# A change to a kernel

A Trainium2 kernel in raw Bass. Each change is traced through the code before it is run; then its result is given, and at the end why.

## The inputs

From the reference program:

~~~python
D_MODEL = 1024
BATCH = 1
SEQ = 256
DEPTH = 2
BRANCH_W = 512
N_BRANCH = 3
CONV_K = 3
POOL_WINDOWS = (2, 4, 8, 16)
N_POOL_GROUPS = 4
POOL_GROUP_W = BRANCH_W // N_POOL_GROUPS
N_HEADS = 8
N_KV_HEADS = 2
HEAD_DIM = 64
KV_W = N_KV_HEADS * HEAD_DIM
WINDOW = 128
BLOCK = 128
ROPE_THETA = 10000.0
NEG_INF = -1e30
D_FF = 3584
N_EXPERTS = 8
TOP_K = 2
D_FF_EXPERT = 1792
PLE_DIM = 256
EPS = 1e-6
OFF_CONV_C = BRANCH_W
OFF_CONV_U = 2 * BRANCH_W
OFF_POOL = 3 * BRANCH_W
OFF_Q = OFF_POOL + BRANCH_W
OFF_K = OFF_Q + N_HEADS * HEAD_DIM
OFF_V = OFF_K + KV_W
OFF_GATE = OFF_V + KV_W
D_IN = OFF_GATE + N_BRANCH * D_MODEL
kernel_name = 'hybrid_conv_pool_swa_moe_trunk'
_drawn_inputs = setup_inputs
def setup_inputs(seed: int = 0) -> dict:
    key = jax.random.key(seed)
    ks = jax.random.split(key, 24)
    def nrm(k, shape, scale):
        return jax.random.normal(k, shape, jnp.float32) * scale
    def gain(k, shape):
        return 1.0 + 0.01 * jax.random.normal(k, shape, jnp.float32)
    n_dense = (DEPTH + 1) // 2
    n_moe = DEPTH // 2
    return {
        'x': nrm(ks[0], (BATCH, SEQ, D_MODEL), 1.0),
        'p': nrm(ks[1], (DEPTH, BATCH, SEQ, PLE_DIM), 1.0),
        'positions': jnp.broadcast_to(jnp.arange(SEQ, dtype=jnp.int32), (BATCH, SEQ)),
        'norm_mix_g': gain(ks[2], (DEPTH, D_MODEL)),
        'w_in': nrm(ks[3], (DEPTH, D_MODEL, D_IN), D_MODEL ** -0.5),
        'conv_w': nrm(ks[4], (DEPTH, CONV_K, BRANCH_W), CONV_K ** -0.5),
        'pool_w': nrm(ks[5], (DEPTH, N_POOL_GROUPS, POOL_GROUP_W, POOL_GROUP_W), POOL_GROUP_W ** -0.5),
        'pool_scale': 1.0 + 0.1 * jax.random.normal(ks[6], (DEPTH, BRANCH_W), jnp.float32),
        'attn_sinks': nrm(ks[7], (DEPTH, N_HEADS), 1.0),
        'w_branch': nrm(ks[8], (DEPTH, N_BRANCH, BRANCH_W, D_MODEL), BRANCH_W ** -0.5),
        'w_out': nrm(ks[9], (DEPTH, D_MODEL, D_MODEL), D_MODEL ** -0.5),
        'norm_ffn_g': gain(ks[10], (DEPTH, D_MODEL)),
        'ffn_w_gu': nrm(ks[11], (n_dense, D_MODEL, 2 * D_FF), D_MODEL ** -0.5),
        'ffn_w_down': nrm(ks[12], (n_dense, D_FF, D_MODEL), D_FF ** -0.5),
        'moe_router': nrm(ks[13], (n_moe, D_MODEL, N_EXPERTS), D_MODEL ** -0.5),
        'moe_w_gu': nrm(ks[14], (n_moe, N_EXPERTS, D_MODEL, 2 * D_FF_EXPERT), D_MODEL ** -0.5),
        'moe_w_down': nrm(ks[15], (n_moe, N_EXPERTS, D_FF_EXPERT, D_MODEL), D_FF_EXPERT ** -0.5),
        'norm_ple_g': gain(ks[16], (DEPTH, D_MODEL)),
        'ple_w_proj': nrm(ks[17], (DEPTH, PLE_DIM, D_MODEL), PLE_DIM ** -0.5),
        'ple_w_gate': nrm(ks[18], (DEPTH, D_MODEL, D_MODEL), D_MODEL ** -0.5),
        'final_norm_g': gain(ks[19], (D_MODEL,)),
    }
def setup_inputs(seed=0):
    import zlib
    import numpy as np
    out = dict(_drawn_inputs(seed))
    spreads = {}
    factors = {'norm_mix_g': 2.716,
     'attn_sinks': 19.205,
     'norm_ffn_g': 13.046,
     'norm_ple_g': 200.0,
     'final_norm_g': 182.558,
     'p': 3.937,
     'ple_w_proj': 3.944,
     'ple_w_gate': 5.795}
    for name, (base, spread) in spreads.items():
        noise = np.random.default_rng([zlib.crc32(name.encode()), seed]).standard_normal(out[name].shape)
        drawn = base * np.exp(spread * noise) if base else spread * noise
        out[name] = __import__('jax').numpy.asarray(drawn.astype(out[name].dtype))
    for name, factor in factors.items():
        out[name] = (out[name] * factor).astype(out[name].dtype)
    return out
~~~

## The kernel

This version passes the check below. Parts that the changes do not touch are left out, as marked.

~~~python
from contextlib import ExitStack
import numpy as np
import concourse.bass as bass
from concourse import mybir
F32 = mybir.dt.float32
F32R = mybir.dt.float32r
I32 = mybir.dt.int32
U32 = mybir.dt.uint32
ALU = mybir.AluOpType
ACT = mybir.ActivationFunctionType
AX = mybir.AxisListType
P = 128
D = 1024
SEQ = 256
NB = SEQ // P
KD = D // P
DEPTH = 2
BW = 512
CH = BW // P
# ... lines 20 to 22 left out
EXPERTS = 8
# ... lines 24 to 33 left out
CHAN_BANKS = (4, 5, 6, 7, 2, 3, 4, 5)
POOL_EVAC = 1
OUT_BANKS = (2, 0)
# ... lines 37 to 42 stand in the diff
T_OUT = T_GATE + 18
T_FFN = [T_OUT + 4, T_OUT + 5]
T_PROJ = [T_FFN[0] + 6 * (D_FF // 512), T_OUT + 4]
# ... lines 46 to 60 left out
EXPERT_TILES = (("gate", 0, 0), ("gate", 0, 1), ("up", 0, 0), ("up", 0, 1),
                ("gate", 1, 0), ("gate", 1, 1), ("up", 1, 0), ("up", 1, 1), ("down", 0, 0), ("down", 0, 1),
                ("gate", 2, 0), ("gate", 2, 1), ("up", 2, 0), ("up", 2, 1), ("down", 1, 0), ("down", 1, 1),
                ("both", 3, 0), ("both", 3, 1), ("down", 2, 0), ("down", 2, 1), ("down", 3, 0))
# ... lines 65 to 75 left out
def turn_bank(n, blk, half):
    if n == 7:
        return 4 + 2 * half + blk
    return (6 + blk, OUT_BANKS[blk])[half] if n == 2 else (6, 4)[half] + blk
def trunk(nc, x, p, positions, norm_mix_g, w_in, conv_w, pool_w, pool_scale, attn_sinks, w_branch,
# ... lines 81 to 83 left out
    with ctx:
        def sb(name, shape, dt=F32):
            return ctx.enter_context(nc.sbuf_tensor(name, shape, dt))
        def sem(name):
            return ctx.enter_context(nc.semaphore(name))
        raw = sb("raw", [P, RAW, TILE])
        split = sb("split", [P, SPLIT, 2, TILE], F32R)
        X = sb("X", [P, NB, D])
# ... lines 92 to 94 left out
        hT = sb("hT", [P, 2, KD, SEQ], F32R)
        br = sb("br", [P, 6, CH * SEQ], F32R)
# ... lines 97 to 104 left out
        prT = sb("prT", [P, 4, P])
# ... lines 106 to 115 left out
        ident = sb("ident", [P, P])
        below = sb("below", [P, P])
        ones = sb("ones", [P, P])
        slot_row = sb("slot_row", [P, P])
# ... lines 120 to 136 left out
        logit = sb("logit", [P, NB, EXPERTS])
        top = sb("top", [P, NB, 8])
        topi = sb("topi", [P, NB, 8], U32)
        topf = sb("topf", [P, NB, 8])
        hot = sb("hot", [P, NB, 2, EXPERTS])
        wts = sb("wts", [P, NB, 4])
        comb = sb("comb", [P, NB, 1])
        sel = sb("sel", [P, NB, EXPERTS])
# ... lines 145 to 147 left out
        more_i = sb("more_i", [P, 1], I32)
        G = sb("G", [P, NB, P], F32R)
        GT = sb("GT", [P, SEQ], F32R)
# ... lines 151 to 157 stand in the diff
        pick_w = sb("pick_w", [P, 2, NB, 2])
        y_rows = nc.dram_tensor("y_rows", [SEQ, D], F32, kind="Internal").ap()
        ye_rows = [None, nc.dram_tensor("ye_rows1", [(EXPERTS - 1) * P, D], F32, kind="Internal").ap(),
# ... lines 161 to 165 left out
        vpad = M[:, 0:2, :].rearrange("p b n -> p (b n)")[:, 0:CH * (SEQ + 2)].rearrange(
            "p (c n) -> p c n", c=CH)
        cacc = [M[:, 0:2, :].rearrange("p b n -> p (b n)")[:, 1536:2048].rearrange("p (c n) -> p c n", c=2),
# ... lines 169 to 174 stand in the diff
        aT_moe = hTf[:, 2 * D:2 * D + 1024].rearrange("p (s k n) -> p s k n", s=2, k=4)
        aT_tail = hTf[:, 3 * D:3 * D + 512].rearrange("p (s k n) -> p s k n", s=2, k=2)
        rows_in, rows_out = Y[:, 0, :], Y[:, 1, :]
        brf = br[:, :, :].rearrange("p r n -> p (r n)")
        spare = [qT[:, :, :].rearrange("p c n -> p (c n)"), kT[:, :, :, :].rearrange("p h s n -> p (h s n)")]
        aT_dense = brf[:, 0:4096].rearrange("p (u s k n) -> p u s k n", u=2, s=2, k=4)
        ps = ctx.enter_context(nc.psum_tensor("ps", [P, 8, 512], F32))
# ... lines 182 to 197 left out
        turned, hT_hi, hT_lo = sem("turned"), sem("hT_hi"), sem("hT_lo")
# ... lines 199 to 212 left out
        out_done, x_out = sem("out_done"), sem("x_out")
# ... lines 214 to 220 left out
        aT_lo = [sem(f"aT_lo{i}") for i in range(3)]
        x_ffn = sem("x_ffn")
        x_moe, x_more = sem("x_moe"), sem("x_more")
# ... lines 224 to 229 stand in the diff
        route_done = [None] + [sem(f"route_done{i}") for i in (1, 2)]
        slots_ready = [None] + [sem(f"slots_ready{i}") for i in (1, 2)]
        rows_landed = [None] + [sem(f"rows_landed{i}") for i in (1, 2)]
# ... lines 233 to 248 left out
        def buffer(t, s):
            at = t - LAYER_T0[1]
            if 0 <= at < EXTRA and at % (SPLIT + 1) == 0:
                return br[:, 2 * s:2 * s + 2, :].rearrange("p r n -> p (r n)")
# ... lines 253 to 265 left out
        def wait_half(eng, b, nh, signal, n0, t, i=0, per=0):
# ... lines 267 to 282 left out
        def _(sp):
# ... lines 284 to 316 left out
            for b in range(NB):
                sp.dma_start(X[:, b, :], x[0, b * P:(b + 1) * P, :]).then_inc(x_in[b], 16)
# ... lines 319 to 372 left out
        def _(pool):
            pool.memset(ones[:, :], 1.0).then_inc(consts, 1)
            pool.memset(power[:, :], -0.5).then_inc(consts, 1)
            pool.memset(ident[:, :], 0.0).then_inc(cstep, 1)
            pool.memset(below[:, :], 1.0).then_inc(cstep, 1)
# ... lines 378 to 391 left out
            pool.affine_select(out=mask[:, :], in_=mask[:, :], compare_op=ALU.is_gt, fill=NEG,
                               base=0, pattern=[[1, SEQ]], channel_multiplier=-1).then_inc(cstep, 1)
            pool.wait_ge(cstep, 4)
            pool.affine_select(out=mask[:, :], in_=mask[:, :], compare_op=ALU.is_ge, fill=NEG,
                               base=P, pattern=[[-1, SEQ]], channel_multiplier=1).then_inc(consts, 1)
# ... lines 397 to 412 left out
            def rms(n):
                for b in range(NB):
                    pool.wait_ge(ms_ready, 2 * (NB * n + b + 1))
                    if n == 0:
                        pool.tensor_scalar(rstd[:, b:b + 1], ms[:, b, 0:1], EPS, None, ALU.add).then_inc(ms_plus, 1)
# ... lines 418 to 436 left out
            def chain(ins):
                done[0] += 1
                ins.then_inc(pool_step, 1)
                pool.wait_ge(pool_step, done[0])
# ... lines 441 to 489 left out
            for l in range(DEPTH):
                for n in range(3):
                    if l and n == 2:
                        pool.wait_ge(y_stored, 16 * NB)
                        pool.wait_ge(turned, 28)
# ... lines 495 to 509 left out
        def _(act):
            def split_hi(t, i=0, per=0, stream=1):
# ... lines 512 to 516 left out
                act.activation(buffer(t, 0), raw[:, t % RAW, :], ACT.Copy).then_inc(hi, 1)
            def turn_hi(n, places=None):
                for at, (b, half) in enumerate(turn_order(n)):
                    if places is None or at in places:
                        act.wait_ge(turned, 4 * n + at + 1)
# ... lines 522 to 527 stand in the diff
                                         scale=g_col[:, 2 * i + k:2 * i + k + 1])
                ins.then_inc(signal, 1)
            def split_gate_hi(i):
# ... lines 531 to 536 left out
            def mean_square(b, nh, ready, count, into=None):
                act.wait_ge(ready, count)
                act.activation(Y[:, b, cols(nh)] if into is None else into, X[:, b, cols(nh)], ACT.Square, scale=D ** -0.5,
                               accum_out=ms[:, b, nh:nh + 1]).then_inc(ms_ready, 1)
            def weight_exp():
                act.wait_ge(sel_ready, 3)
# ... lines 543 to 546 left out
            def store_y(b):
                act.wait_ge(y_ready, 2 * (NB * 4 + b + 1))
                act.dma_start(y_rows[b * P:(b + 1) * P, :], Y[:, b, :]).then_inc(y_stored, 16)
# ... lines 550 to 589 left out
            def expert(s, t0, i, last):
                used = STREAMS[s][3]
                for j in range(BODY_TILES):
# ... lines 593 to 608 left out
                    if j == AT_LAST:
                        act.wait_ge(a_turned[s], LAST_F + 1 + i * (LAST_F + 1))
                        act.activation(aT_tail[:, 0], ps[:, 7, 0:SEQ].rearrange("p (k n) -> p k n", k=2),
                                       ACT.Copy).then_inc(aT_hi[s], 1)
                        if not last:
                            gather_hi(s, 1, 2 + i * 2)
                    if last and s == 1 and j == AT_SILU[1]:
                        act.wait_ge(gT_turned, 1)
                        act.activation(GT[:, :], ps[:, 7, 0:SEQ], ACT.Copy).then_inc(gT_ready, 1)
                for nh in range(2):
# ... lines 619 to 622 left out
                    if last and s == 1:
                        act.activation(ye[:, 0, cols(nh)], ps[:, nh, :], ACT.Copy).then_inc(ye_hi, 1)
                    else:
                        act.wait_ge(rows_free[s], 1 + i)
                        act.activation(rows_out[:, cols(nh)], ps[:, nh, :], ACT.Copy).then_inc(down_free[s], 1)
# ... lines 628 to 669 left out
            for l in range(DEPTH):
# ... lines 671 to 680 left out
                for b in range(NB):
                    wait_product(act, b, NB - 1, kv_done, l + 1, t0 + 2)
                    act.activation(v_sb[:, b, :], ps[:, 2 + b, P:2 * P], ACT.Copy).then_inc(v_ready, 1)
# ... lines 684 to 705 left out
                for c in range(6):
                    for step in range(3):
# ... lines 708 to 718 left out
                        if at == 17:
                            turn_hi(4 * l + 1, (0, 1))
# ... lines 721 to 728 left out
                        if at == ATT_OUT:
                            act.wait_ge(att_done, l + 1)
                            for h in range(2):
                                act.activation(brv[:, 4, 2 * h:2 * h + 2, :],
                                               ps[:, 2 + h, :].rearrange("p (c n) -> p c n", c=2), ACT.Copy
                                               ).then_inc(att_hi, 1)
                if l == 0:
                    act.wait_ge(router_lo, 1)
                    act.activation(router_split[:, :, 0], router_sb[:, :, :], ACT.Copy).then_inc(router_hi, 1)
                split_hi(t0 + T_OUT + 2)
                turn_hi(4 * l + 1, (2, 3))
                split_hi(t0 + T_OUT + 3)
                for nh in range(2):
                    mean_square(0, nh, x_out, 4 * l + nh + 1)
# ... lines 743 to 759 stand in the diff
                u = t0 + T_PLE[l]
                if l:
# ... lines 762 to 769 left out
                if l == 0:
                    for nh in range(2):
                        mean_square(1, nh, x_ffn, nh + 3)
# ... lines 773 to 775 left out
                turn_hi(4 * l + 3, (0, 1))
# ... lines 777 to 780 left out
                turn_hi(4 * l + 3, (2, 3))
# ... lines 782 to 817 left out
        def _(dve):
            done = [0]
            def chain(ins):
                done[0] += 1
                ins.then_inc(dve_step, 1)
                dve.wait_ge(dve_step, done[0])
# ... lines 824 to 828 left out
            def gate_lo(t, signal, i):
                for k in range(2):
                    ins = dve.scalar_tensor_tensor(out=slot(t, 1, D)[:, k, :], in0=raw_slot(t, D)[:, k, :],
                                                   scalar=g_col[:, 2 * i + k:2 * i + k + 1],
                                                   in1=slot(t, 0, D)[:, k, :].bitcast(F32),
                                                   op0=ALU.mult, op1=ALU.subtract)
# ... lines 835 to 839 left out
            def norm(n, b):
                dve.wait_ge(g_in, 16 * n)
                dve.wait_ge(rstd_ready, NB * n + b + 1)
                for nh in range(2):
                    dve.scalar_tensor_tensor(out=Y[:, b, cols(nh)], in0=X[:, b, cols(nh)],
                                             scalar=rstd[:, b:b + 1], in1=g_row[:, cols(nh)],
                                             op0=ALU.mult, op1=ALU.mult).then_inc(y_ready, 1)
            def turn_lo(n, places=None):
                for at, (b, half) in enumerate(turn_order(n)):
                    if places is None or at in places:
                        dve.wait_ge(hT_hi, 4 * n + at + 1)
                        ks = slice(4 * half, 4 * half + 4)
                        dve.tensor_tensor(hT[:, 1, ks, b * P:(b + 1) * P],
# ... lines 853 to 858 stand in the diff
                                  pT[:, 0].bitcast(F32), ALU.subtract).then_inc(pT_lo, 1)
            def add_half_to_x(b, nh, bank, signal):
                dve.tensor_tensor(X[:, b, cols(nh)], ps[:, bank, :], X[:, b, cols(nh)], ALU.add
                                  ).then_inc(signal, 1)
            def rotate(src, dst, nh, b, nth):
# ... lines 864 to 869 left out
                for s in range(2):
                    cosb = cos1[:, b, :].unsqueeze(1).broadcast_to([P, nh, HALF])
                    sinb = sin2[:, b, s, :].unsqueeze(1).broadcast_to([P, nh, HALF])
# ... lines 873 to 875 left out
                for d in dst:
                    ins = dve.tensor_tensor(d, t1.rearrange("p h s d -> p h (s d)"),
                                            t2.rearrange("p h s d -> p h (s d)"), ALU.add)
# ... lines 879 to 883 left out
            def mask_scores(l, u):
# ... lines 885 to 892 left out
                for h in range(nh):
                    ins = dve.scalar_tensor_tensor(out=s3[:, h, :], in0=ps[:, 6, h * n:(h + 1) * n],
                                                   scalar=HD ** -0.5, in1=mask[:, SEQ - n:SEQ],
                                                   op0=ALU.mult, op1=ALU.add)
                chain(ins)
                chain(dve.tensor_reduce(mx[:, 0:nh], s3, AX.X, ALU.max))
                chain(dve.tensor_tensor(mx[:, 0:nh], mx[:, 0:nh], sinks_sb[:, h0:h0 + nh], ALU.max))
                dve.tensor_scalar(nmx[:, u % 2, 0:nh], mx[:, 0:nh], -1.0, None, ALU.mult)
                dve.tensor_tensor(esk[:, u % 2, 0:nh], sinks_sb[:, h0:h0 + nh], mx[:, 0:nh], ALU.subtract
                                  ).then_inc(masked, 1)
            def scale_probs(l, u):
                nh = 4 if u < 2 else 2
                dve.wait_ge(exped, 6 * l + u + 1)
                chain(dve.tensor_tensor(rden[:, 0:nh], den[:, u % 2, 0:nh], esk[:, u % 2, 0:nh], ALU.add))
# ... lines 907 to 911 left out
            def build_g():
                for b in range(NB):
                    ins = dve.tensor_scalar(G[:, b, :], slot_row[:, :], rank[:, b:b + 1], None, ALU.is_equal)
                ins.then_inc(g_ready, 1)
# ... lines 916 to 924 stand in the diff
                dve.wait_ge(xe_hi[s], n + half + 1)
                ks = slice(4 * half, 4 * half + 4)
                dve.tensor_tensor(xe[:, 1, ks, :], ps[:, 2 + half, :].rearrange("p (k n) -> p k n", k=4),
                                  xe[:, 0, ks, :].bitcast(F32), ALU.subtract).then_inc(xe_lo[s], 1)
            def dense(t0):
                for j in range(DENSE_N):
                    for f in range(DENSE_F):
# ... lines 932 to 937 left out
                        if j == turn_tile(f) + 1:
                            for b in range(NB):
                                dve.wait_ge(aT_hi[0], NB * f + b + 1)
                                dve.tensor_tensor(aT_dense[:, f % 2, 1, :, tokens(b)],
                                                  ps[:, 6 + b, :].rearrange("p (k n) -> p k n", k=4),
                                                  aT_dense[:, f % 2, 0, :, tokens(b)].bitcast(F32), ALU.subtract
# ... lines 944 to 952 left out
            def add_pick(s, n):
                b, k = n // 2, n % 2
                dve.wait_ge(picks_in[n % 2], 16 * (2 * (s - 1) + n // 2 + 1))
                dve.scalar_tensor_tensor(out=X[:, b, :], in0=Y[:, n % 2, :],
                                         scalar=pick_w[:, s - 1, b, k:k + 1], in1=X[:, b, :],
                                         op0=ALU.mult, op1=ALU.add).then_inc(picks_used, 1)
                dve.wait_ge(picks_used, 4 * (s - 1) + n + 1)
            def expert(s, t0, i, last):
                used = STREAMS[s][3]
                for j in range(BODY_TILES):
# ... lines 963 to 976 left out
                    if j in AT_EVICT:
                        dve.wait_ge(aT_hi[s], AT_EVICT.index(j) + 1 + i * (LAST_F + 1))
                        dve.tensor_tensor(aT_moe[:, 1], ps[:, 6, :].rearrange("p (k n) -> p k n", k=4),
                                          aT_moe[:, 0].bitcast(F32), ALU.subtract).then_inc(aT_lo[s], 1)
# ... lines 981 to 990 left out
                    if j == AT_LAST:
                        dve.wait_ge(aT_hi[s], LAST_F + 1 + i * (LAST_F + 1))
                        dve.tensor_tensor(aT_tail[:, 1], ps[:, 7, 0:SEQ].rearrange("p (k n) -> p k n", k=2),
                                          aT_tail[:, 0].bitcast(F32), ALU.subtract).then_inc(aT_lo[s], 1)
# ... lines 995 to 998 left out
                if last and s == 1:
                    for nh in range(2):
                        dve.wait_ge(ye_hi, nh + 1)
                        dve.tensor_tensor(ye[:, 1, cols(nh)], ps[:, nh, :], ye[:, 0, cols(nh)].bitcast(F32),
                                          ALU.subtract).then_inc(ye_lo, 1)
            def token_weights():
# ... lines 1005 to 1009 left out
                for b in range(NB):
                    chain(dve.tensor_scalar(comb[:, b, 0:1], hot[:, b, 0, last:], wts[:, b, 2:3], None, ALU.mult))
                    chain(dve.scalar_tensor_tensor(out=comb[:, b, 0:1], in0=hot[:, b, 1, last:],
                                                   scalar=wts[:, b, 3:4], in1=comb[:, b, 0:1],
                                                   op0=ALU.mult, op1=ALU.add))
            place, first, second, row = place2[:, 0], pick[:, 1], pick[:, 2], pick[:, 3]
            def token_rows():
                chain(dve.tensor_scalar(place2[:, 1], place, -float(P), None, ALU.add))
                chain(dve.scalar_tensor_tensor(out=row, in0=topf[:, :, 0:2], scalar=float(P), in1=place,
                                               op0=ALU.mult, op1=ALU.add))
                chain(dve.tensor_scalar(second, place, float(P), None, ALU.is_ge))
                chain(dve.tensor_scalar(first, second, -1.0, 1.0, ALU.mult, ALU.add))
                chain(dve.tensor_tensor(pick[:, 4], first, hot[:, :, :, EXPERTS - 1], ALU.mult))
                chain(dve.tensor_tensor(first, first, pick[:, 4], ALU.subtract))
            def token_picks():
                for i, mine in enumerate((first, second)):
                    if i:
                        chain(dve.tensor_scalar(row, row, -float(P), None, ALU.add))
                    chain(dve.tensor_tensor(pick[:, 5], row, mine, ALU.mult))
                    chain(dve.tensor_copy(pick_row[:, i], pick[:, 5]))
                    ins = dve.tensor_tensor(pick_w[:, i], wts[:, :, 2:4], mine, ALU.mult)
                chain(ins)
                dve.sem_inc(picked, 2)
# ... lines 1033 to 1038 stand in the diff
                for half in range(2):
                    gather_lo(s, half, 0)
                if s == 1:
# ... lines 1042 to 1050 left out
            def add_last(b, nh):
                dve.wait_ge(scattered, 2 * nh + b + 1)
                dve.scalar_tensor_tensor(
                    out=X[:, b, cols(nh)], in0=ps[:, SCATTER_BANKS[b] + nh, :],
                    scalar=comb[:, b, 0:1], in1=X[:, b, cols(nh)], op0=ALU.mult, op1=ALU.add
# ... lines 1056 to 1077 left out
            def piece_lo(k):
# ... lines 1079 to 1083 left out
                dve.tensor_tensor(split[:, 0, 1, cs], raw[:, 0, cs], split[:, 0, 0, cs].bitcast(F32),
                                  ALU.subtract).then_inc(first_lo if k < PIECES - 1 else lo_ready, 1)
# ... lines 1086 to 1124 left out
            for l in range(DEPTH):
# ... lines 1126 to 1144 left out
                for j in range(8):
# ... lines 1146 to 1157 left out
                    if j in (6, 7):
# ... lines 1159 to 1164 left out
                        dve.tensor_tensor(brv[:, 1, cs, :], ctmp, brv[:, 0, cs, :].bitcast(F32),
                                          ALU.subtract).then_inc(conv_lo, 1)
# ... lines 1167 to 1214 left out
                if l == 0:
                    dve.tensor_tensor(router_sb[:, :, :], router_sb[:, :, :],
                                      g_router[:, :].unsqueeze(2).broadcast_to([P, KD, EXPERTS]), ALU.mult
                                      ).then_inc(router_lo, 1)
                    dve.wait_ge(router_hi, 1)
                    dve.tensor_tensor(router_split[:, :, 1], router_sb[:, :, :],
                                      router_split[:, :, 0].bitcast(F32), ALU.subtract).then_inc(router_lo, 1)
                split_lo(t0 + T_OUT + 2)
                turn_lo(4 * l + 1, (2, 3))
                split_lo(t0 + T_OUT + 3)
                for nh in range(2):
                    wait_half(dve, 0, nh, out_done, 3 * l, t0 + T_OUT + 3)
                    add_half_to_x(0, nh, OUT_BANKS[0] + nh, x_out)
                norm(3 * l + 1, 0)
                split_lo(t0 + T_OUT + 4)
                if l == 0:
                    turn_lo(2, (0, 1))
                for nh in range(2):
                    if l:
                        turn_lo(6, (nh,))
                    wait_half(dve, 1, nh, out_done, 3 * l, t0 + T_OUT + 3)
                    add_half_to_x(1, nh, OUT_BANKS[1] + nh, x_out)
# ... lines 1237 to 1267 stand in the diff
                        ins = dve.tensor_tensor(nth[:, b], hot[:, b],
                                                earlier[:, b].unsqueeze(1).broadcast_to([P, 2, EXPERTS]), ALU.mult)
# ... lines 1270 to 1278 stand in the diff
                    dve.tensor_copy(more_i[:, :], most[:, 1:2]).then_inc(routed, 1)
                    split_lo(t0 + T_OUT + 5)
                    split_lo(t0 + T_OUT + 6)
# ... lines 1282 to 1292 left out
                    turn_lo(7, (0,))
                    add_last(1, 1)
                    turn_lo(7, (1,))
                    split_gate_lo(1)
                    turn_lo(7, (2, 3))
                    dve.wait_ge(x_moe, 2 * NB)
                if l == 0:
                    norm(2, 1)
                    turn_lo(3)
# ... lines 1302 to 1339 left out
        def _(pe):
# ... lines 1341 to 1348 left out
            def turn(n, src, ready, places=None):
                for at, (b, half) in enumerate(turn_order(n)):
                    if places is None or at in places:
                        pe.wait_ge(*ready(b, half))
                        for k in range(4):
                            ins = pe.transpose(ps[:, turn_bank(n, b, half), k * P:(k + 1) * P],
                                               src[:, b, (4 * half + k) * P:(4 * half + k + 1) * P],
                                               ident[:, :])
                        ins.then_inc(turned, 1)
# ... lines 1358 to 1366 left out
            def idle_work(count, bank, lhs=below, rhs=ident):
                for _ in range(count):
                    pe.matmul(ps[:, bank, 0:P], lhs[:, :], rhs[:, :], start=True, stop=True)
# ... lines 1370 to 1443 left out
            def first_gate(t0):
                for b in range(NB):
                    for half in range(2):
                        pe.wait_ge(hT_lo, 8 + 2 * b + half + 1)
# ... lines 1448 to 1475 left out
            def dense(t0):
                first_gate(t0)
                for j, (kind, f, part) in enumerate(DENSE_TILES):
# ... lines 1479 to 1495 left out
                    elif kind != "down":
                        for b in range(NB):
# ... lines 1498 to 1501 left out
                            for k in range(4):
                                ins = product(ps[:, (4 if kind == "gate" else 6) + b, :],
                                              pair(hT, 4 * part + k, tokens(b)), tile_pair(t, 512, k, slice(0, 512)),
# ... lines 1505 to 1510 left out
                            turn_dense(n)
            def lists(s):
# ... lines 1513 to 1519 stand in the diff
                pe.wait_ge(rows_landed[s], n)
                for k in range(KD):
                    ins = pe.transpose(ps[:, 2 + k // 4, k % 4 * P:(k % 4 + 1) * P],
                                       rows_in[:, k * P:(k + 1) * P], ident[:, :])
                    if k % 4 == 3:
                        ins.then_inc(gathered[s], 1)
            def turn_act(s, f, i, last):
# ... lines 1527 to 1529 left out
                for k in range(4 if f < LAST_F else 2):
                    ins = pe.transpose(ps[:, 6 if f < LAST_F else 7, k * P:(k + 1) * P],
                                       tmp[:, k * P:(k + 1) * P], ident[:, :])
                ins.then_inc(a_turned[s], 1)
            def expert(s, t0, i, last):
                _, _, lo, used = STREAMS[s]
                for j, (kind, f, part) in enumerate(EXPERT_TILES):
# ... lines 1537 to 1565 left out
                    if j == AT_ROUTE and last and s == 1:
                        pe.wait_ge(g_ready, 1)
                        for b in range(NB):
                            ins = pe.transpose(ps[:, 7, tokens(b)], G[:, b, :].bitcast(F32), ident[:, :])
# ... lines 1570 to 1573 left out
                        turn_rows(s, 32 + i * 16)
            def scatter(b, nh):
                for k in range(2):
# ... lines 1577 to 1585 stand in the diff
                                        router_split[:, k].rearrange("p s e -> p (s e)"),
                                        start=k + s == 0, stop=k + s == KD)
                if half:
                    ins.then_inc(logit_done, 1)
            def experts(s, t0):
                if s == 2:
                    lists(2)
# ... lines 1593 to 1598 left out
            def proj_part(b, nh):
                t = LAYER_T0[1] + T_PROJ[1]
                if b + nh == 0:
                    pe.wait_ge(lo_ready, t + 1)
                if nh == 0:
                    pe.wait_ge(x_out, 4 + 2 * (b + 1))
                for k in range(2):
                    ins = product(ps[:, PROJ_BANKS[1][b] + nh, :], pair(pT, k, tokens(b)),
                                  tile_pair(t, D, k, slice(nh * 512, (nh + 1) * 512)), k == 0, k == 1)
                ins.then_inc(tile_used if b and nh else proj_done, 1)
# ... lines 1609 to 1628 left out
            for l in range(DEPTH):
                t0 = LAYER_T0[l]
                for b, i in ((0, 0), (0, 1), (1, 0), (1, 1)) if l else ((0, 0), (1, 0), (0, 1), (1, 1)):
# ... lines 1632 to 1634 left out
                    pe.wait_ge(hT_lo, 16 * l + 2 * b + i + 1 if l else 2 * i + b + 1)
# ... lines 1636 to 1690 left out
                for c in range(6):
                    r, nh = c // 2, c % 2
                    for step in range(3):
# ... lines 1694 to 1708 left out
                        else:
# ... lines 1710 to 1713 left out
                            for b in range(NB):
                                if c:
                                    pe.wait_ge(merged, 12 * l + NB * (c - 1) + b + 1)
                                for k in range(CH):
                                    lh = [brv[:, 2 * r + s, k, tokens(b)] for s in range(2)]
                                    ins = product(ps[:, b, :], lh, tile_pair(t, 512, k, slice(0, 512)),
# ... lines 1720 to 1726 left out
                        if at == 15:
                            turn(4 * l + 1, M, lambda b, half: (merged, 12 * l + 8 + b + 1), (0, 1))
                quad(t0 + T_OUT, hT, OUT_BANKS,
                     {(0, 0): [(hT_lo, 16 * l + 5)],
                      (0, 1): [(hT_lo, 16 * l + 6), (merged, 12 * l + 12)],
                      (2, 0): [(hT_lo, 16 * l + 7)], (2, 1): [(hT_lo, 16 * l + 8)]}, out_done,
                     {(1, 0, 0, 0): lambda: turn(
                         4 * l + 1, M, lambda b, half: (merged, 12 * l + 10 + b + 1), (2, 3)),
                      (1, 1, 1, 1) if l else (3, 1, 0, 0): (
                          lambda: turn(6, X, lambda b, half: (x_out, 4 + 2 * b + half + 1), (0, 1))) if l else (
                          lambda: turn(2, Y, y_of(1), (0, 1)))}, QUAD_STEPS)
                if l == 1:
# ... lines 1739 to 1766 stand in the diff
                        pe.wait_ge(ye_lo, 2)
                        pe.sem_inc(tile_used2, BODY_TILES)
                        experts(2, BODY_TILES)
# ... lines 1770 to 1772 left out
                if l == 0:
                    wide(t0 + T_PROJ[0], (0,), 1, pT, PROJ_BANKS[0],
                         lambda b: [(x_ffn, 2 * b + 2)], proj_done,
                         ((0, 0, 1, 1), lambda: turn(3, Y, y_of(2), (0, 1))))
                    turn(3, Y, y_of(2), (2, 3))
# ... lines 1778 to 1782 left out
                def last_turn(*places):
                    turn(7, X, lambda b, half: (x_moe, 2 * half + b + 1), places)
# ... lines 1785 to 1811 left out
~~~

## The check

Each version is built for the chip and then run in the instruction-level simulator with its race detector on. The run must end, and the outputs must be finite and agree with the reference within bounds. A version can fail by a data race, a semaphore race, a deadlock, NaN or inf, wrong values, a read of memory that it has not written, or a refusal by the build. The simulator fills memory that was never written with NaN and refuses most reads of bytes that still belong to an earlier tile.

## Change 1, to the kernel above

~~~diff
--- before.py
+++ after.py
@@ -37,6 +37,7 @@
 PROJ_BANKS = [(0, 2), (2, 0)]
 SCATTER_BANKS = (2, 6)
 LOGIT_BANKS = (6, 4)
+LAST_BANKS = (5, 0)
 T_CHAN = 3
 PIECES = 4
 T_GATE = T_CHAN + 8
@@ -151,7 +152,7 @@
         tok_f = sb("tok_f", [P, NB])
         slot_tok = sb("slot_tok", [P, EXPERTS], U32)
         nth = sb("nth", [P, NB, 2, EXPERTS])
-        tok_hot = sb("tok_hot", [P, NB, 2, EXPERTS])
+        tok_hot = sb("tok_hot", [P, NB, 2, EXPERTS], F32R)
         place2 = sb("place2", [P, 2, NB, 2])
         pick = sb("pick", [P, 6, NB, 2])
         pick_row = sb("pick_row", [P, 2, NB, 2], U32)
@@ -169,6 +170,7 @@
                 tmp[:, 512:1024].rearrange("p (c n) -> p c n", c=2)]
         ctmp = tmp[:, 0:512].rearrange("p (c n) -> p c n", c=2)
         brv = br[:, :, :].rearrange("p r (c n) -> p r c n", c=CH)
+        list_hot = br[:, 0, 0:512].rearrange("p (c n) -> p c n", c=4)
         xe = br[:, 4:6, :].rearrange("p s (k n) -> p s k n", k=KD)
         hTf = hT[:, :, :, :].rearrange("p s k n -> p (s k n)")
         ye = hTf[:, 0:2 * D].rearrange("p (s n) -> p s n", s=2)
@@ -224,6 +226,7 @@
         logit_done, route_step, sel_ready, rank_done = (
             sem("logit_done"), sem("route_step"), sem("sel_ready"), sem("rank_done"))
         router_hi, router_lo = sem("router_hi"), sem("router_lo")
+        last_turned, last_hi, last_lo = sem("last_turned"), sem("last_hi"), sem("last_lo")
         routed, y_stored, tok_ready = sem("routed"), sem("y_stored"), sem("tok_ready")
         g_ready, load_done = sem("g_ready"), sem("load_done")
         lists_ready = [None] + [sem(f"lists_ready{i}") for i in (1, 2)]
@@ -522,6 +525,15 @@
                         act.activation(hT[:, 0, 4 * half:4 * half + 4, b * P:(b + 1) * P],
                                        ps[:, turn_bank(n, b, half), :].rearrange("p (k n) -> p k n", k=4),
                                        ACT.Copy).then_inc(hT_hi, 1)
+            def last_rows_hi(piece):
+                if piece:
+                    act.wait_ge(turned, 28)
+                else:
+                    act.wait_ge(last_turned, 1)
+                ks = slice(4 + 2 * piece, 6 + 2 * piece)
+                act.activation(hT[:, 0, ks, P:2 * P],
+                               ps[:, LAST_BANKS[piece], 0:256].rearrange(
+                                   "p (k n) -> p k n", k=2), ACT.Copy).then_inc(hT_hi if piece else last_hi, 1)
             def gate_hi(t, signal, i):
                 for k in range(2):
                     ins = act.activation(slot(t, 0, D)[:, k, :], raw_slot(t, D)[:, k, :], ACT.Copy,
@@ -743,17 +755,20 @@
                 split_hi(t0 + T_OUT + 4)
                 turn_hi(4 * l + 2, (0, 1))
                 split_hi(t0 + T_OUT + 5)
-                if l:
-                    store_y(0)
-                    turn_hi(6, (2, 3))
-                for nh in range(2):
-                    mean_square(1, nh, x_out, 4 * l + nh + 3)
-                if l == 0:
+                if l == 0:
+                    for nh in range(2):
+                        mean_square(1, nh, x_out, nh + 3)
                     turn_hi(2, (2, 3))
                     dense(t0 + T_FFN[0])
                 else:
+                    store_y(0)
+                    mean_square(1, 0, x_out, 7)
+                    turn_hi(6, (2,))
+                    mean_square(1, 1, x_out, 8)
+                    for piece in range(2):
+                        last_rows_hi(piece)
+                    store_y(1)
                     split_hi(t0 + T_OUT + 6)
-                    store_y(1)
                     weight_exp()
                     proj_out_of(1, 0)
                     experts(1, t0 + T_FFN[1])
@@ -853,6 +868,28 @@
                                           ps[:, turn_bank(n, b, half), :].rearrange("p (k n) -> p k n", k=4),
                                           hT[:, 0, ks, b * P:(b + 1) * P].bitcast(F32), ALU.subtract
                                           ).then_inc(hT_lo, 1)
+            def last_rows_lo(piece):
+                if piece:
+                    dve.wait_ge(hT_hi, 28)
+                else:
+                    dve.wait_ge(last_hi, 1)
+                ks = slice(4 + 2 * piece, 6 + 2 * piece)
+                dve.tensor_tensor(hT[:, 1, ks, P:2 * P],
+                                  ps[:, LAST_BANKS[piece], 0:256].rearrange(
+                                      "p (k n) -> p k n", k=2),
+                                  hT[:, 0, ks, P:2 * P].bitcast(F32), ALU.subtract
+                                  ).then_inc(hT_lo if piece else last_lo, 1)
+            def pick_two(b):
+                dve.wait_ge(logit_done, b + 1)
+                chain(dve.tensor_reduce(logit[:, b, :], ps[:, LOGIT_BANKS[b], 0:2 * EXPERTS].rearrange(
+                    "p (s e) -> p e s", s=2), AX.X, ALU.add))
+                chain(dve.max(top[:, b, :], logit[:, b, :]))
+                chain(dve.max_index(topi[:, b, :], top[:, b, :], logit[:, b, :]))
+                chain(dve.tensor_tensor(
+                    hot[:, b], slot_row[:, 0:EXPERTS].unsqueeze(1).broadcast_to([P, 2, EXPERTS]),
+                    topi[:, b, 0:2].unsqueeze(2).broadcast_to([P, 2, EXPERTS]), ALU.is_equal))
+                dve.tensor_tensor(sel[:, b, :], hot[:, b, 0, :], hot[:, b, 1, :], ALU.add
+                                  ).then_inc(sel_ready, 1)
             def p_lo(l, bank):
                 dve.wait_ge(pT_hi, l + 1)
                 dve.tensor_tensor(pT[:, 1], ps[:, bank, :].rearrange("p (k n) -> p k n", k=2),
@@ -916,9 +953,10 @@
             def build_lists(s):
                 for b in range(NB):
                     for k in range(2):
-                        ins = dve.tensor_scalar(prT[:, 2 * b + k, :], slot_row[:, :], place2[:, s - 1, b, k:k + 1],
+                        ins = dve.tensor_scalar(list_hot[:, 2 * b + k, :], slot_row[:, :], place2[:, s - 1, b, k:k + 1],
                                                 None, ALU.is_equal)
                 ins.then_inc(lists_ready[s], 1)
+            def take_lists(s):
                 dve.wait_ge(route_done[s], 1)
                 dve.tensor_copy(slot_tok[:, :], ps[:, 7, SEQ:SEQ + EXPERTS]).then_inc(slots_ready[s], 1)
             def gather_lo(s, half, n):
@@ -1033,6 +1071,7 @@
             def experts(s, t0):
                 if s == 2:
                     build_lists(2)
+                    take_lists(2)
                     dve.sem_inc(lo_ready2, BODY_TILES)
                     for t in range(2):
                         split_lo(BODY_TILES + t, stream=2)
@@ -1237,31 +1276,25 @@
                 if l == 0:
                     split_lo(t0 + T_OUT + 5)
                     norm(1, 1)
-                turn_lo(4 * l + 2, (2, 3))
+                if l == 0:
+                    turn_lo(2, (2, 3))
+                else:
+                    turn_lo(6, (2,))
+                    for piece in range(2):
+                        last_rows_lo(piece)
                 u = t0 + T_PLE[l]
                 if l == 0:
                     dense(t0 + T_FFN[0])
                     dve.wait_ge(x_ffn, 2 * NB)
                 else:
+                    norm(4, 1)
                     for b in range(NB):
-                        dve.wait_ge(logit_done, b + 1)
-                        both = ps[:, LOGIT_BANKS[b], 0:2 * EXPERTS]
-                        chain(dve.tensor_copy(logit[:, b, :], both[:, EXPERTS:]))
-                        chain(dve.tensor_tensor(logit[:, b, :], both[:, 0:EXPERTS], logit[:, b, :], ALU.add))
-                        chain(dve.max(top[:, b, :], logit[:, b, :]))
-                        chain(dve.max_index(topi[:, b, :], top[:, b, :], logit[:, b, :]))
-                        chain(dve.tensor_copy(topf[:, b, :], topi[:, b, :]))
-                        chain(dve.tensor_tensor(
-                            hot[:, b], slot_row[:, 0:EXPERTS].unsqueeze(1).broadcast_to([P, 2, EXPERTS]),
-                            topf[:, b, 0:2].unsqueeze(2).broadcast_to([P, 2, EXPERTS]), ALU.is_equal))
-                        dve.tensor_tensor(sel[:, b, :], hot[:, b, 0, :], hot[:, b, 1, :], ALU.add
-                                          ).then_inc(sel_ready, 1)
+                        pick_two(b)
                     dve.tensor_tensor(wts[:, :, 0:1], top[:, :, 1:2], top[:, :, 0:1], ALU.subtract
                                       ).then_inc(sel_ready, 1)
                     dve.wait_ge(tok_ready, NB)
                     for b in range(NB):
                         dve.tensor_scalar(tok_hot[:, b], hot[:, b], tok_f[:, b:b + 1], None, ALU.mult)
-                    norm(4, 1)
                     dve.wait_ge(rank_done, 1)
                     earlier = ps[:, 6, 64:80].rearrange("p (b e) -> p b e", b=NB)
                     for b in range(NB):
@@ -1270,9 +1303,11 @@
                     chain(ins)
                     chain(dve.tensor_reduce(place2[:, 0], nth[:, :, :, :], AX.X, ALU.add))
                     build_lists(1)
+                    take_lists(1)
                     chain(dve.scalar_tensor_tensor(out=rank[:, :], in0=earlier[:, :, EXPERTS - 1], scalar=1.0,
                                                    in1=sel[:, :, EXPERTS - 1], op0=ALU.add, op1=ALU.mult))
                     chain(dve.tensor_scalar(rank[:, :], rank[:, :], -1.0, None, ALU.add))
+                    chain(dve.tensor_copy(topf[:, :, :], topi[:, :, :]))
                     dve.wait_ge(load_done, 1)
                     chain(dve.tensor_reduce(most[:, 0:1], ps[:, 4, 64:72], AX.X, ALU.max))
                     chain(dve.tensor_scalar(most[:, 1:2], most[:, 0:1], float(P), None, ALU.is_gt))
@@ -1513,7 +1548,7 @@
                 pe.wait_ge(lists_ready[s], 1)
                 for b in range(NB):
                     for k in range(2):
-                        ins = pe.matmul(ps[:, 7, SEQ:SEQ + EXPERTS], prT[:, 2 * b + k, :], tok_hot[:, b, k, :],
+                        ins = pe.matmul(ps[:, 7, SEQ:SEQ + EXPERTS], list_hot[:, 2 * b + k, :], tok_hot[:, b, k, :],
                                         start=b + k == 0, stop=b + k == NB)
                 ins.then_inc(route_done[s], 1)
             def turn_rows(s, n):
@@ -1577,9 +1612,22 @@
                     ins = pe.matmul(ps[:, SCATTER_BANKS[b] + nh, :], GT[:, tokens(b)], ye[:, k, cols(nh)],
                                     start=k == 0, stop=k == 1)
                 ins.then_inc(scattered, 1)
+            def turn_last():
+                pe.wait_ge(x_out, 4 + 2 * NB)
+                for k in range(4):
+                    ins = pe.transpose(ps[:, LAST_BANKS[k // 2], k % 2 * P:(k % 2 + 1) * P],
+                                       X[:, 1, (4 + k) * P:(5 + k) * P], ident[:, :])
+                    if k == 1:
+                        ins.then_inc(last_turned, 1)
+                ins.then_inc(turned, 1)
             def logits(b, half):
-                pe.wait_ge(hT_lo, 24 + 2 * b + half + 1)
+                if b and half:
+                    pe.wait_ge(last_lo, 1)
+                else:
+                    pe.wait_ge(hT_lo, 24 + 2 * b + half + 1)
                 for k in range(4 * half, 4 * half + 4):
+                    if b and k == KD - 2:
+                        pe.wait_ge(hT_lo, 28)
                     for s in range(2):
                         ins = pe.matmul(ps[:, LOGIT_BANKS[b], 0:2 * EXPERTS],
                                         hT[:, s, k, tokens(b)],
@@ -1739,28 +1787,28 @@
                     pe.wait_ge(router_lo, 2)
                     turn(6, X, lambda b, half: (x_out, 4 + 2 * b + half + 1), (2,))
                     logits(0, 0)
-                    turn(6, X, lambda b, half: (x_out, 4 + 2 * b + half + 1), (3,))
+                    turn_last()
                     logits(0, 1)
                     logits(1, 0)
                     logits(1, 1)
-                    idle_work(6, 5)
                 if l == 0:
                     dense(t0 + T_FFN[0])
                 else:
+                    proj_part(0, 0)
+                    pe.wait_ge(sel_ready, 1)
+                    pe.matmul(ps[:, 6, 64:72], below[:, :], sel[:, 0, :], start=True, stop=True)
+                    pe.matmul(ps[:, 6, 72:80], ones[:, :], sel[:, 0, :], start=True, stop=False)
                     pe.wait_ge(sel_ready, 2)
-                    pe.matmul(ps[:, 6, 64:80], below[:, :], sel[:, :, :].rearrange("p b e -> p (b e)"),
-                              start=True, stop=False)
-                    pe.matmul(ps[:, 6, 72:80], ones[:, :], sel[:, 0, :], start=False, stop=True
+                    pe.matmul(ps[:, 6, 72:80], below[:, :], sel[:, 1, :], start=False, stop=True
                               ).then_inc(rank_done, 1)
+                    proj_part(0, 1)
+                    lists(1)
                     pe.matmul(ps[:, 4, 64:72], ones[:, :], sel[:, 0, :], start=True, stop=False)
                     pe.matmul(ps[:, 4, 64:72], ones[:, :], sel[:, 1, :], start=False, stop=True
                               ).then_inc(load_done, 1)
-                    idle_work(8, 5)
-                    lists(1)
-                    proj_part(0, 0)
-                    proj_part(0, 1)
                     proj_part(1, 0)
                     proj_part(1, 1)
+                    idle_work(8, 5)
                     pe.wait_ge(proj_out, NB + 1)
                     more = experts(1, t0 + T_FFN[1])
                     with pe.If(more > 0):
~~~

### Trace

1. The hunks in order.
- `LAST_BANKS = (5, 0)`: two PSUM banks.
- `tok_hot` becomes F32R.
- `list_hot`: `br[:, 0, 0:512]` viewed as [P, 4, 128], F32R.
- New semaphores `last_turned`, `last_hi`, `last_lo`.
- ACT `last_rows_hi`: banks 5 and 0 into `hT[:, 0, 4:8, P:2P]`; layer-1 ACT order changed.
- DVE `last_rows_lo`, `pick_two` (reduce from PSUM, `topi` read directly).
- `build_lists` writes `list_hot`; `take_lists` split off.
- `norm(4, 1)` moves ahead of the picks; the `topf` copy moves later.
- PE `lists` reads `list_hot`; `turn_last`; new waits in `logits`; rank matmuls split in three; `proj_part(0, *)`, the load matmuls and `idle_work` moved.

2. Counts. Norm 6 owns values 25 to 28 of `turned`, `hT_hi`, `hT_lo`. `turn_last` adds one to `turned` (28), piece 1 adds one to `hT_hi` (28) and one to `hT_lo` (28). The totals match the removed place 3. `turn_last` waits `x_out` 8, as `4 + 2*1 + 1 + 1` did. Each `last_*` semaphore gets one increment and one wait for 1.

3. Cycle? DVE: `turn_lo(6, (2,))` needs `hT_hi` 27. ACT gives it after `mean_square(1, 0, x_out, 7)` and `turned` 27; PE gives that after `x_out` 7. `norm(4, 1)` waits `rstd_ready` 10, which follows `mean_square(1, 1, x_out, 8)`, issued on ACT before `last_rows_hi`. `store_y(1)` waits `y_ready` 20 from `norm(4, 1)`, which needs only `last_hi` and `hT_hi` 28, both earlier on ACT. `split_hi(t0 + T_OUT + 6)` now follows `store_y(1)`; DVE needs it only after `routed`. `proj_part(0, 0)` waits `lo_ready` for tile `T_OUT + 4`, split by DVE before the second block's adds. The chain resolves.

4. Bank 0 in `turn_last`. `OUT_BANKS[1] + 0 = 0` is read by `add_half_to_x(1, 0, ...)`, which gives `x_out` 7; the transposes wait for 8. `turn_bank(6, b, half)` gives 6, 4, 7, 5, so bank 5 was already the target of place 3. ACT reads bank 5 after `last_turned` while PE writes bank 0: different banks. DVE reads bank 5 after `last_hi` and bank 0 after `hT_hi` 28, each behind ACT's read.

5. `logits(1, 1)`: k = 4, 5 wait `last_lo` 1; k = 6 (`KD - 2`) waits `hT_lo` 28. In `logits(1, 0)` k runs 0 to 3, so the inner wait is not reached. Every `hT` piece read has its own wait.

6. Bank 0 later. `PROJ_BANKS[1] = (2, 0)`: `proj_part(0, 0)` bank 2, `(0, 1)` bank 3, `(1, 0)` bank 0. Banks 2, 3 were read under `x_out` 5, 6, and `proj_part(0, 0)` waits 6. Bank 0 is written after PE's wait on `hT_lo` 28, incremented by DVE's last read of it.

7. Bank 6, rank matmuls. `pick_two(0)` reads `ps[:, 6, 0:16]` in a chained instruction before `sel_ready` 1; PE writes bank 6 after that wait. Meanwhile `pick_two(1)` reads bank 4. DVE returns to bank 6 after `rank_done`. Written bits: matmul 1 sets columns 64:72. Matmul 2 with `start=True` clears the bank's bits, and the Trainium skill, "PSUM — Partial Sum Buffer", says this clears bits and leaves data, so 64:72 keeps its sums. Matmul 3 adds onto 72:80, whose bits matmul 2 set. Result: earlier[0] = below·sel0, earlier[1] = ones·sel0 + below·sel1, as before.

8. Bank 4, load matmuls. They follow `sel_ready` 2, which follows the chained read of bank 4 in `pick_two(1)`. DVE waits `load_done` after `take_lists(1)`, which waits `route_done`; PE issues `lists(1)` first, then the load matmuls with no DVE wait between. No cycle arises. Bank 5: `idle_work(8, 5)` follows the wait on `last_lo`.

9. `list_hot` aliases `br[:, 0, 0:512]`. Writers before: the branch outputs `brv`, read by the PE products. Is `br` also a weight buffer? `buffer(t, s)` returns `br[:, 2s:2s+2]` for layer-1 tiles with `at < EXTRA` and `at % (SPLIT + 1) == 0`. `T_CHAN = 3`, `T_GATE = 11`, `T_OUT = 29`. `brv` is written during the channel and attention stages of the same layer and read in the gate stage, so tiles held in `br` must end before that. The values of `EXTRA` and `SPLIT` are left out. `build_lists(1)` follows `rank_done`, an increment on a matmul issued after the branch products; that skill page says matmuls complete in program order. `xe` is `br[:, 4:6]`, disjoint. `build_lists(2)` overwrites `list_hot` after `take_lists(1)` waited `route_done[1]`. The PE read waits `lists_ready[s]`, carried by the last of four DVE writes.

10. `tok_hot` is written without a chain, then DVE runs chained instructions before `lists_ready`; the order of writer and PE reader is unchanged. Token numbers up to 255 and 0/1 flags need 8 significant bits. Both operands of the `lists` matmul are F32R, with 128 stationary columns and 8 moving columns. The logits matmul has F32R operands with 16 columns. On a lower limit of columns for float32r the Trainium skill does not say.

11. `pick_two` operands. The reduce has one PSUM input, viewed [P, 8, 2] with steps 1 and 8 inside the bank, summing the two halves. The `is_equal` takes float32 `slot_row` and U32 `topi`; the Trainium skill, "VectorE: DVE Perf Modes", says integer operands are converted to fp32, exact below 2^24, and the indices are 0 to 7. `topi` is read after the chained `max_index`. The `wts` line reads `top[:, 0]` and `top[:, 1]`, both chained.

12. `topf` is now written after the `rank` lines. Its printed reader is `token_rows`, whose call is left out; no printed line between `pick_two` and the copy reads `topf`, and the lines up to `routed` do not call it. The copy is chained and covers both blocks.

13. `Y[:, 1]`. `mean_square(1, nh)` writes its scratch there, `norm(4, 1)` overwrites it after `rstd_ready` 10, `store_y(1)` reads it after `y_ready` 20. `hT[:, 0, 4:8, P:2P]` is overwritten after `turned` 28 or `last_turned`, both on PE instructions issued after the `quad` that read `hT`; the same holds for the lo half through ACT's signal.

14. Weighing. No printed line gives a fault certain on every schedule. The riskiest new access is the reuse of bank 0 by `turn_last` and then `proj_part(1, 0)`, closed by `pe.wait_ge(x_out, 4 + 2 * NB)` and `pe.wait_ge(hT_lo, 28)`. Next come the alias of `list_hot` onto `br`, closed by `dve.wait_ge(rank_done, 1)`, and the build's acceptance of the 8-column F32R matmul and the mixed-dtype compare. The version is expected to pass.

Verdict before the run: it passes the check (chance of passing: 71 in 100).

### Result

The version passed the check. It also gave the right result on a Trainium2 chip.

## Why change 1 passed

A near version failed with a data race:

~~~text
PsumBankConflict: PSUM bank conflict (core 0): Activation READ(ps) and the earlier PE WRITE(ps) both use PSUM bank 5, partitions 0-31, and nothing orders them: the earlier instruction is PE instruction #3504 and engine Activation is only synchronized with PE instructions through #3502.
Prior Instruction I-8708 :  PE Matmult out=[dt.float32@ps_set+2944:[[4096, 128], [1, 128]]] in=[dt.float32@ident_set:[[128, 128], [1, 128]], dt.float32@X_set+1920:[[2048, 128], [1, 128]]] start_tensor_calc=True stop_tensor_calc=True is_transpose=True tile_size=(128, 128) tile_position=(0, 0)  update:S[turned]++1
[cut]
~~~

From that version to this one:

~~~diff
--- before.py
+++ after.py
@@ -38,4 +38,5 @@
 SCATTER_BANKS = (2, 6)
 LOGIT_BANKS = (6, 4)
+LAST_BANKS = (5, 0)
 T_CHAN = 3
 PIECES = 4
@@ -532,5 +533,5 @@
                 ks = slice(4 + 2 * piece, 6 + 2 * piece)
                 act.activation(hT[:, 0, ks, P:2 * P],
-                               ps[:, turn_bank(6, 1, 1), piece * 256:(piece + 1) * 256].rearrange(
+                               ps[:, LAST_BANKS[piece], 0:256].rearrange(
                                    "p (k n) -> p k n", k=2), ACT.Copy).then_inc(hT_hi if piece else last_hi, 1)
             def gate_hi(t, signal, i):
@@ -875,5 +876,5 @@
                 ks = slice(4 + 2 * piece, 6 + 2 * piece)
                 dve.tensor_tensor(hT[:, 1, ks, P:2 * P],
-                                  ps[:, turn_bank(6, 1, 1), piece * 256:(piece + 1) * 256].rearrange(
+                                  ps[:, LAST_BANKS[piece], 0:256].rearrange(
                                       "p (k n) -> p k n", k=2),
                                   hT[:, 0, ks, P:2 * P].bitcast(F32), ALU.subtract
@@ -1615,5 +1616,5 @@
                 pe.wait_ge(x_out, 4 + 2 * NB)
                 for k in range(4):
-                    ins = pe.transpose(ps[:, turn_bank(6, 1, 1), k * P:(k + 1) * P],
+                    ins = pe.transpose(ps[:, LAST_BANKS[k // 2], k % 2 * P:(k % 2 + 1) * P],
                                        X[:, 1, (4 + k) * P:(5 + k) * P], ident[:, :])
                     if k == 1:
~~~

The weakest place is the early signal in `turn_last`: `ins.then_inc(last_turned, 1)` at `k == 1` releases ACT while PE still has transposes k = 2 and 3 to run. The line that keeps it right is `LAST_BANKS = (5, 0)` with `LAST_BANKS[k // 2]`: k = 0, 1 go to bank 5, k = 2, 3 to bank 0, so ACT's piece-0 read meets no PE write.

The near version put all four into `turn_bank(6, 1, 1)`, which is 4 + 1 = 5. The message names the PE side: a transpose from `X_set+1920` = 1024 + 7·128, so k = 3, into `ps_set+2944` = 5·512 + 384, carrying `turned`++. ACT was synchronized only through #3502, the k = 1 transpose, two before #3504; the reader is likely `last_rows_hi(0)`. Its columns 0:256 were disjoint from 384:512. The deciding rule is in the Trainium skill, "PSUM — Partial Sum Buffer": two engines on one bank × quadrant collide even at different addresses. Message and page agree. In the original kernel all four transposes shared bank 5, but `turn_hi` waited for `turned` 28, carried by the last one.

Bank 0 is free because `pe.wait_ge(x_out, 4 + 2 * NB)` follows its read, and `pe.wait_ge(hT_lo, 28)` precedes `proj_part(1, 0)`.

The trace in hindsight. The forecast was right. Step 4 decided it: "ACT reads bank 5 after `last_turned` while PE writes bank 0: different banks." Step 14 ranked the reuse of bank 0 first; the near version shows the early `last_turned` read was the place that broke. One clause is too narrow: step 3 says `norm(4, 1)` "needs only `last_hi` and `hT_hi` 28", but `norm` itself waits for `g_in` 64 and for the `rstd_ready` 10 named earlier in that step; `last_hi` and `hT_hi` 28 come before it only by DVE program order. The conclusion of that step stands, and the other steps hold on recount. Step 3 used `rstd_ready` through partly left-out `rms` lines, step 9 inferred the life of tiles in `br` without `EXTRA` and `SPLIT`, and step 12 rested on the unprinted call of `token_rows`. The pass and the chip run settle those for these inputs, together with the 8-column F32R matmul and the U32 compare.

To carry over. When a change adds an early semaphore increment partway through a group of PE writes to PSUM, compute the bank of every write still to come and check that it differs from the bank (and quadrant) the released reader touches, or that PE first waits for that reader; disjoint columns of one bank do not suffice.
